# Decode MoBA key scoring: page-at-a-time transposes with a second pair of transposed-key buffers and two more PSUM banks

A Trainium2 kernel in raw Bass, reviewed for correctness before it was run.

## The reference

~~~python
import jax, jax.numpy as jnp
from jax import lax
import numpy as np
D_MODEL = 2048
BATCH = 1
SEQ = 256
DEPTH = 1
DEC_BATCH = 8
DEC_SEQ = 4
PAST_LEN = 1024
PAGE_SIZE = 128
MLSTM_HEADS = 8
MLSTM_DH = 128
MLSTM_W = MLSTM_HEADS * MLSTM_DH
MLSTM_CHUNK = 64
MOBA_HEADS = 8
MOBA_DH = 128
MOBA_W = MOBA_HEADS * MOBA_DH
MOBA_BLOCK = 256
MOBA_TOPK = 3
MOBA_QCHUNK = 32
N_MEM = 256
XATTN_HEADS = 4
XATTN_DH = 128
XATTN_W = XATTN_HEADS * XATTN_DH
D_FF = -(-8 * D_MODEL // (3 * 256)) * 256
NORM_EPS = 1e-6
IN_SPLITS = (MLSTM_W, MLSTM_W, MLSTM_W, MLSTM_W, 2 * MLSTM_HEADS, MOBA_W, MOBA_W, MOBA_W, D_MODEL, D_MODEL)
IN_WIDTH = sum(IN_SPLITS)
IN_OFFSETS = tuple(sum(IN_SPLITS[:i + 1]) for i in range(len(IN_SPLITS) - 1))
kernel_name = 'hybrid_mlstm_moba_xattn_decode_step'
def rms_norm(x, g):
    xf = x.astype(jnp.float32)
    y = xf * lax.rsqrt(jnp.mean(xf * xf, axis=-1, keepdims=True) + NORM_EPS)
    return (y * g.astype(jnp.float32)).astype(x.dtype)
def alibi_slopes(n):
    return jnp.exp2(-8.0 * jnp.arange(1, n + 1, dtype=jnp.float32) / n)
def mlstm_chunkwise(q, k, v, ig, lf, C0, n0, m0):
    B, T, H, DH = q.shape
    L = MLSTM_CHUNK if T % MLSTM_CHUNK == 0 else T
    nc = T // L
    def chunks(a):
        return jnp.moveaxis(a.reshape((B, nc, L) + a.shape[2:]), 1, 0)
    causal = jnp.tril(jnp.ones((L, L), dtype=bool))[None, :, :, None]
    def step(carry, xs):
        C, n, m = carry
        qc, kc, vc, igc, lfc = xs
        b = jnp.cumsum(lfc, axis=1)
        logw = jnp.where(causal, b[:, :, None, :] - b[:, None, :, :] + igc[:, None, :, :], -jnp.inf)
        log_prev = b + m[:, None, :]
        m_t = jnp.maximum(log_prev, jnp.max(logw, axis=2))
        w = jnp.exp(logw - m_t[:, :, None, :])
        w_prev = jnp.exp(log_prev - m_t)
        s = jnp.einsum('bjhd,bshd->bjsh', qc, kc) * w
        num = jnp.einsum('bjsh,bshe->bjhe', s, vc) + w_prev[..., None] * jnp.einsum('bjhd,bhde->bjhe', qc, C)
        den = jnp.sum(s, axis=2) + w_prev * jnp.einsum('bjhd,bhd->bjh', qc, n)
        h = num / jnp.maximum(jnp.abs(den), jnp.exp(-m_t))[..., None]
        m_end = m_t[:, -1]
        w_end = jnp.exp(b[:, -1:] - b + igc - m_end[:, None])
        decay = jnp.exp(b[:, -1] + m - m_end)
        C = decay[..., None, None] * C + jnp.einsum('bsh,bshd,bshe->bhde', w_end, kc, vc)
        n = decay[..., None] * n + jnp.einsum('bsh,bshd->bhd', w_end, kc)
        return (C, n, m_end), h
    (C, n, m), hs = lax.scan(step, (C0, n0, m0), (chunks(q), chunks(k), chunks(v), chunks(ig), chunks(lf)))
    return jnp.moveaxis(hs, 0, 1).reshape(B, T, H, DH), C, n, m
def moba_attention(q, pos, k_all, v_all):
    B, T, H, DH = q.shape
    NB = k_all.shape[1] // MOBA_BLOCK
    kb = k_all.reshape(B, NB, MOBA_BLOCK, H, DH)
    vb = v_all.reshape(B, NB, MOBA_BLOCK, H, DH)
    kbar = jnp.mean(kb, axis=2, dtype=jnp.float32)
    topk = min(MOBA_TOPK, NB)
    slopes = alibi_slopes(H)
    qb = MOBA_QCHUNK if T % MOBA_QCHUNK == 0 else T
    nq = T // qb
    q_chunks = jnp.moveaxis(q.reshape(B, nq, qb, H, DH), 1, 0)
    pos_chunks = pos.reshape(nq, qb)
    b_idx = jnp.arange(B)[:, None, None, None]
    h_idx = jnp.arange(H)[None, None, :, None]
    blk_ids = jnp.arange(NB)
    offs = jnp.arange(MOBA_BLOCK)
    def attend(args):
        qq, pp = args
        own = pp // MOBA_BLOCK
        gate = jnp.einsum('bthd,bnhd->bthn', qq.astype(jnp.float32), kbar)
        past_blk = (blk_ids[None, :] < own[:, None])[None, :, None, :]
        gate = jnp.where(past_blk, gate, -jnp.inf)
        _, top = lax.top_k(gate, topk)
        own_b = jnp.broadcast_to(own[None, :, None, None], (B, qb, H, 1)).astype(top.dtype)
        sel = jnp.concatenate([top, own_b], axis=-1)
        blk_ok = jnp.concatenate([top < own_b, jnp.ones_like(own_b, dtype=bool)], axis=-1)
        kg = kb[b_idx, sel, :, h_idx]
        vg = vb[b_idx, sel, :, h_idx]
        dist = pp[None, :, None, None, None] - (sel[..., None] * MOBA_BLOCK + offs)
        ok = blk_ok[..., None] & (dist >= 0)
        s = (jnp.einsum('bthd,bthnkd->bthnk', qq, kg).astype(jnp.float32)
             - slopes[None, None, :, None, None] * dist.astype(jnp.float32))
        s = jnp.where(ok, s, -jnp.inf)
        p = jax.nn.softmax(s.reshape(B, qb, H, -1), axis=-1).reshape(s.shape)
        return jnp.einsum('bthnk,bthnkd->bthd', p.astype(vg.dtype), vg).astype(q.dtype)
    out = lax.map(attend, (q_chunks, pos_chunks))
    return jnp.moveaxis(out, 0, 1).reshape(B, T, H, DH)
def memory_kv(mem, norm_mem, w_xk, w_xv):
    B, M, _ = mem.shape
    mn = rms_norm(mem, norm_mem)
    return ((mn @ w_xk).reshape(B, M, XATTN_HEADS, XATTN_DH),
            (mn @ w_xv).reshape(B, M, XATTN_HEADS, XATTN_DH))
def cross_attend(xn, mem_k, mem_v, w_xq, w_xo):
    B, T, _ = xn.shape
    q = (xn @ w_xq).reshape(B, T, XATTN_HEADS, XATTN_DH) * (XATTN_DH ** -0.5)
    s = jnp.einsum('bthd,bmhd->bhtm', q, mem_k).astype(jnp.float32)
    p = jax.nn.softmax(s, axis=-1).astype(mem_v.dtype)
    o = jnp.einsum('bhtm,bmhd->bthd', p, mem_v).reshape(B, T, XATTN_W).astype(xn.dtype)
    return o @ w_xo
def decoder_layer(x, pos, C0, n0, m0, past_k, past_v, mem_k, mem_v, W):
    B, T, _ = x.shape
    f32 = jnp.float32
    xn = rms_norm(x, W['norm_mix'])
    q_m, k_m, v_m, o_m, if_pre, q_a, k_a, v_a, g_m, g_a = jnp.split(xn @ W['w_in'], IN_OFFSETS, axis=-1)
    gates = if_pre.astype(f32) + W['b_if'].astype(f32)
    ig = gates[..., :MLSTM_HEADS]
    lf = jax.nn.log_sigmoid(gates[..., MLSTM_HEADS:])
    hm = lambda a: a.reshape(B, T, MLSTM_HEADS, MLSTM_DH).astype(f32)
    h_m, C, n, m = mlstm_chunkwise(hm(q_m), hm(k_m) * (MLSTM_DH ** -0.5), hm(v_m), ig, lf,
                                   C0.astype(f32), n0.astype(f32), m0.astype(f32))
    h_m = (h_m * lax.rsqrt(jnp.mean(h_m * h_m, axis=-1, keepdims=True) + NORM_EPS)
           * W['mh_gain'].astype(f32).reshape(MLSTM_HEADS, MLSTM_DH))
    h_m = (h_m.reshape(B, T, MLSTM_W) * jax.nn.sigmoid(o_m.astype(f32))).astype(x.dtype)
    ha = lambda a: a.reshape(B, T, MOBA_HEADS, MOBA_DH)
    k_a, v_a = ha(k_a), ha(v_a)
    if past_k is None:
        k_all, v_all = k_a, v_a
    else:
        k_all = jnp.concatenate([past_k, k_a.astype(past_k.dtype)], axis=1)
        v_all = jnp.concatenate([past_v, v_a.astype(past_v.dtype)], axis=1)
    pad = (-k_all.shape[1]) % MOBA_BLOCK
    if pad:
        k_all = jnp.pad(k_all, ((0, 0), (0, pad), (0, 0), (0, 0)))
        v_all = jnp.pad(v_all, ((0, 0), (0, pad), (0, 0), (0, 0)))
    h_a = moba_attention(ha(q_a) * (MOBA_DH ** -0.5), pos, k_all, v_all).reshape(B, T, MOBA_W)
    u = jax.nn.sigmoid(g_m) * (h_m @ W['w_proj_m']) + jax.nn.sigmoid(g_a) * (h_a @ W['w_proj_a'])
    x = x + u @ W['w_out']
    x = x + cross_attend(rms_norm(x, W['norm_xattn']), mem_k, mem_v, W['w_xq'], W['w_xo'])
    xf = rms_norm(x, W['norm_ffn'])
    x = x + (jax.nn.silu(xf @ W['w_ffn_gate']) * (xf @ W['w_ffn_up'])) @ W['w_ffn_down']
    return x, k_a, v_a, C, n, m
def setup_inputs(seed: int = 0) -> dict:
    key = jax.random.key(seed)
    ks = iter(jax.random.split(key, 48))
    n_pages = PAST_LEN // PAGE_SIZE
    n_used = DEC_BATCH * n_pages
    n_phys = n_used + max(1, n_used // 4)
    D, L = D_MODEL, DEPTH
    def nrm(shape, scale=1.0):
        return scale * jax.random.normal(next(ks), shape, jnp.float32)
    def gain(n):
        return 1.0 + nrm((L, n), 0.01)
    page_table = jax.random.permutation(next(ks), n_phys)[:n_used].reshape(DEC_BATCH, n_pages).astype(jnp.int32)
    b_if = jnp.concatenate([nrm((L, MLSTM_HEADS), 0.1),
                            jnp.linspace(3.0, 6.0, MLSTM_HEADS, dtype=jnp.float32)[None] + nrm((L, MLSTM_HEADS), 0.1)], axis=-1)
    return {
        'x_prompt': nrm((BATCH, SEQ, D)),
        'x_sample': nrm((DEC_BATCH, DEC_SEQ, D)),
        'cache_k': nrm((L, n_phys, PAGE_SIZE, MOBA_HEADS, MOBA_DH)),
        'cache_v': nrm((L, n_phys, PAGE_SIZE, MOBA_HEADS, MOBA_DH)),
        'cache_mem_k': nrm((L, DEC_BATCH, N_MEM, XATTN_HEADS, XATTN_DH)),
        'cache_mem_v': nrm((L, DEC_BATCH, N_MEM, XATTN_HEADS, XATTN_DH)),
        'state_C': nrm((L, DEC_BATCH, MLSTM_HEADS, MLSTM_DH, MLSTM_DH), 0.5),
        'state_n': 0.5 * jnp.abs(nrm((L, DEC_BATCH, MLSTM_HEADS, MLSTM_DH))),
        'state_m': nrm((L, DEC_BATCH, MLSTM_HEADS)),
        'page_table': page_table,
        'mem_prompt': nrm((BATCH, N_MEM, D)),
        'norm_mix': gain(D),
        'w_in': nrm((L, D, IN_WIDTH), D ** -0.5),
        'b_if': b_if,
        'mh_gain': gain(MLSTM_W),
        'w_proj_m': nrm((L, MLSTM_W, D), MLSTM_W ** -0.5),
        'w_proj_a': nrm((L, MOBA_W, D), MOBA_W ** -0.5),
        'w_out': nrm((L, D, D), D ** -0.5),
        'norm_xattn': gain(D),
        'norm_mem': gain(D),
        'w_xq': nrm((L, D, XATTN_W), D ** -0.5),
        'w_xk': nrm((L, D, XATTN_W), D ** -0.5),
        'w_xv': nrm((L, D, XATTN_W), D ** -0.5),
        'w_xo': nrm((L, XATTN_W, D), XATTN_W ** -0.5),
        'norm_ffn': gain(D),
        'w_ffn_gate': nrm((L, D, D_FF), D ** -0.5),
        'w_ffn_up': nrm((L, D, D_FF), D ** -0.5),
        'w_ffn_down': nrm((L, D_FF, D), D_FF ** -0.5),
        'norm_final': 1.0 + nrm((D,), 0.01),
    }
def reference(x_prompt, x_sample, cache_k, cache_v, cache_mem_k, cache_mem_v, state_C, state_n, state_m,
              page_table, mem_prompt, norm_mix, w_in, b_if, mh_gain, w_proj_m, w_proj_a, w_out,
              norm_xattn, norm_mem, w_xq, w_xk, w_xv, w_xo, norm_ffn, w_ffn_gate, w_ffn_up, w_ffn_down,
              norm_final):
    B, T, _ = x_prompt.shape
    DB, TS, _ = x_sample.shape
    past = page_table.shape[1] * cache_k.shape[2]
    pos_p = jnp.arange(T, dtype=jnp.int32)
    pos_s = past + jnp.arange(TS, dtype=jnp.int32)
    hp, hs = x_prompt, x_sample
    kp_l, vp_l, Cp_l, np_l, mp_l, mkp_l, mvp_l = [], [], [], [], [], [], []
    ks_l, vs_l, Cs_l, ns_l, ms_l = [], [], [], [], []
    for l in range(DEPTH):
        W = dict(norm_mix=norm_mix[l], w_in=w_in[l], b_if=b_if[l], mh_gain=mh_gain[l],
                 w_proj_m=w_proj_m[l], w_proj_a=w_proj_a[l], w_out=w_out[l],
                 norm_xattn=norm_xattn[l], w_xq=w_xq[l], w_xo=w_xo[l],
                 norm_ffn=norm_ffn[l], w_ffn_gate=w_ffn_gate[l], w_ffn_up=w_ffn_up[l],
                 w_ffn_down=w_ffn_down[l])
        mk_p, mv_p = memory_kv(mem_prompt, norm_mem[l], w_xk[l], w_xv[l])
        C0 = jnp.zeros((B, MLSTM_HEADS, MLSTM_DH, MLSTM_DH), jnp.float32)
        n0 = jnp.zeros((B, MLSTM_HEADS, MLSTM_DH), jnp.float32)
        m0 = jnp.zeros((B, MLSTM_HEADS), jnp.float32)
        hp, kp, vp, Cp, n_p, mp = decoder_layer(hp, pos_p, C0, n0, m0, None, None, mk_p, mv_p, W)
        past_k = cache_k[l][page_table].reshape(DB, past, MOBA_HEADS, MOBA_DH)
        past_v = cache_v[l][page_table].reshape(DB, past, MOBA_HEADS, MOBA_DH)
        hs, k_s, v_s, Cs, n_s, ms = decoder_layer(hs, pos_s, state_C[l], state_n[l], state_m[l],
                                                  past_k, past_v, cache_mem_k[l], cache_mem_v[l], W)
        kp_l.append(kp); vp_l.append(vp); Cp_l.append(Cp); np_l.append(n_p); mp_l.append(mp)
        mkp_l.append(mk_p); mvp_l.append(mv_p)
        ks_l.append(k_s); vs_l.append(v_s); Cs_l.append(Cs); ns_l.append(n_s); ms_l.append(ms)
    y_prompt = rms_norm(hp, norm_final)
    y_sample = rms_norm(hs, norm_final)
    k_prompt = jnp.stack(kp_l)
    v_prompt = jnp.stack(vp_l)
    C_prompt = jnp.stack(Cp_l).astype(state_C.dtype)
    n_prompt = jnp.stack(np_l).astype(state_n.dtype)
    m_prompt = jnp.stack(mp_l).astype(state_m.dtype)
    mem_k_prompt = jnp.stack(mkp_l)
    mem_v_prompt = jnp.stack(mvp_l)
    k_sample = jnp.stack(ks_l).astype(cache_k.dtype)
    v_sample = jnp.stack(vs_l).astype(cache_v.dtype)
    C_sample = jnp.stack(Cs_l).astype(state_C.dtype)
    n_sample = jnp.stack(ns_l).astype(state_n.dtype)
    m_sample = jnp.stack(ms_l).astype(state_m.dtype)
    return (y_prompt, y_sample, k_prompt, v_prompt, C_prompt, n_prompt, m_prompt, mem_k_prompt, mem_v_prompt,
            k_sample, v_sample, C_sample, n_sample, m_sample)
_drawn_inputs = setup_inputs
def setup_inputs(seed=0):
    import zlib
    import numpy as np
    out = dict(_drawn_inputs(seed))
    spreads = {}
    factors = {'norm_mix': 3.188,
     'mh_gain': 8.0,
     'norm_xattn': 8.0,
     'norm_mem': 5.703,
     'norm_ffn': 7.738,
     'norm_final': 5.702}
    for name, (base, spread) in spreads.items():
        noise = np.random.default_rng([zlib.crc32(name.encode()), seed]).standard_normal(out[name].shape)
        drawn = base * np.exp(spread * noise) if base else spread * noise
        out[name] = __import__('jax').numpy.asarray(drawn.astype(out[name].dtype))
    for name, factor in factors.items():
        out[name] = (out[name] * factor).astype(out[name].dtype)
    return out
~~~

## The kernel before

This version passed the check below.

Parts that the change does not touch are left out, as marked.

~~~python
import numpy as np
import concourse.bass as bass
from concourse import mybir
from contextlib import ExitStack
F32 = mybir.dt.float32
F32R = mybir.dt.float32r
I32 = mybir.dt.int32
ACT = mybir.ActivationFunctionType
ALU = mybir.AluOpType
AX = mybir.AxisListType.X
ds = bass.ds
P = 128
D = 2048
KT = D // P
TP, NB, TS = 256, 8, 4
NS = NB * TS
NT = TP + NS
H, DH = 8, 128
XH = 4
FF = 5632
PAGES, PAST = 8, 1024
BLOCKS = 4
MEM = 256
FH = FF // P // 2
FU = FH // 2
OWN = NS - TS
NEG = -1e30
EPS = 1e-6
SCALE = float(DH) ** -0.5
W_IF = 4 * H * DH
W_QA = W_IF + 2 * H
W_GM = W_QA + 3 * H * DH
W_GA = W_GM + D
SLOTS = 3
GROUPS = P // NS
UNIT = KT * 256
CONST = dict(ident=128, cadd=384, cdist=384, sadd=32, tri=128, tris=32, lastp=128, lasts=32,
             bmask=8, lastm=8, slopes=8, rank=4)
CW = sum(CONST.values())
def constants():
# ... lines 41 to 70 left out
    return blob, np.tile(dec, (GROUPS, 1))
# ... lines 72 to 110 left out
class Chain:
# ... lines 112 to 124 left out
    def sync(self):
        self.eng.wait_ge(self.sem, self.i * self.per + (self.base + self.k))
def build(nc, a, o):
    N_PHYS = a["cache_k"].shape[1]
# ... lines 129 to 149 left out
    with ctx:
        arena_at = (nc.sbuf_base + 31) // 32 * 32
        top = [arena_at]
        def at(name, shape, offset, dt=F32):
            return nc.alloc_sbuf_tensor_at(name, shape, dt, offset=offset)
        def put(name, shape, dt=F32):
# ... lines 156 to 158 left out
            assert top[0] <= nc.sbuf_usable_end, (name, top[0])
            return at(name, shape, off, dt)
        def sem(name):
            return ctx.enter_context(nc.semaphore(name))
# ... lines 163 to 176 left out
        K = {}
# ... lines 178 to 193 left out
        htmp = put("m_htmp", [P, 2, NT])
        gT = at("m_gT", [16, NT], ha0)
        arow = at("m_arow", [H, 2, NT], ha0)
        gtok = put("m_gtok", [P, 3, 16])
        lf, btok, atok, m0tok, mt = [put(f"m_{n}", [P, 3, H]) for n in ("lf", "b", "a", "m0", "mt")]
# ... lines 199 to 220 left out
        aq, ak, av = [put(f"a_{n}T", [P, 2, NT]) for n in "qkv"]
        pX, pXT = put("a_P", [P, 2, 384]), put("a_PT", [P, 2, 384])
        kst, vst = put("a_kst", [P, 3, 2, P]), put("a_vst", [P, 3, 2, P])
        arm, asum = put("a_max", [P, 2, 2]), put("a_sum", [P, 2, 2])
        atmp = put("a_tmp", [P, 2, TP])
        dtab = put("d_table", [P, PAST + OWN + NS])
        ptab = put("d_pages", [1, NB * PAGES], I32)
        moba_end = top[0]
        top[0] = s0 + 4 * (2 * H * NS + H * P)
        KTb = [put(f"d_KT{n}", [P, 4, P]) for n in range(2)]
        qpad = put("d_qpad", [P, H * (NS + TS)])
        gs, geq, pen = put("d_gate", [P, BLOCKS]), put("d_eq", [P, BLOCKS]), put("d_pen", [P, BLOCKS])
        dmn, dmx, dsum = put("d_min", [P, 1]), put("d_max", [P, 1]), put("d_sum", [P, 1])
        dp_at = top[0]
        DP = put("d_P", [P, PAST + NS])
        PT = at("d_PT", [P, PAGES, P], dp_at)
        PTown = put("d_PT_own", [NS, P])
        hrow = put("d_hrow", [P, 2 * P])
        hsd = put("d_h", [P, H, NS])
        assert top[0] <= s0 + 4 * KT * NT
        top[0] = s0 + 4 * KT * NT
        pm_w = put("w_pm_raw", [P, H * 256])
        assert top[0] <= moba_end - 4 * (PAST + OWN + NS) - 4 * NB * PAGES
        U = at("x_um", [P, KT, NT], xT_at)
        sg = at("x_gates", [P, 2, NT], blob_at + 4 * CONST["ident"])
        assert 2 * NT <= CONST["cadd"] + CONST["cdist"]
        top[0] = s0
        U2 = put("x_u", [P, KT, NT])
        ut = put("x_tmp", [P, NT])
        top[0] = s0
        memT = put("c_memT", [P, KT, MEM])
# ... lines 252 to 258 left out
        mkT, mvT = put("c_mkT", [P, XH, MEM]), put("c_mvT", [P, XH, MEM])
        mKt, mVt = put("c_mKtok", [P, 2, XH * DH]), put("c_mVtok", [P, 2, XH * DH])
        assert top[0] <= behind
        top[0] = free0
        xrow = at("c_rows", [P, 2, XH * DH], free0)
        xP, xPT = put("c_P", [P, XH, 2, MEM]), put("c_PT", [P, XH, 2 * MEM])
        octx = put("c_ctx", [P, XH, NT])
        ctxh, ctxl = put("c_ctx_hi", [P, XH, NT], F32R), put("c_ctx_lo", [P, XH, NT], F32R)
        xmx, xsm = put("c_max", [P, XH, 2]), put("c_sum", [P, XH, 2])
        smx, ssm = put("c_smax", [P, 2]), put("c_ssum", [P, 2])
        xKT = [put(f"c_KT{n}", [P, 4, P]) for n in range(2)]
        assert top[0] <= s0
        top[0] = behind
# ... lines 272 to 283 left out
        B = [ctx.enter_context(nc.psum_tensor(f"bank{b}", [P, 512], F32)) for b in range(8)]
        G = B[0:2]
        PARAMS = 16 * 13
        ML_DVE, MO_DVE = 38, 7
# ... lines 288 to 308 left out
        (a_s1, a_x, a_p, a_pn, a_ptr, a_ptc, a_pv, a_tmp, a_hi, a_lo, a_ktr, a_kc, a_vtr, a_vc, a_ks, a_vs, a_vcp) = sems(
            "a_", "scores x_ready p_ready p_scaled p_transposed pt_copied pv tmp_ready h_hi h_lo k_transposed k_copied "
            "v_transposed v_copied k_stored v_stored v_sample_copied")
        (d_tab, d_pg, d_q, d_tr, d_ss, d_kta, d_ktd, d_sc, d_sm, d_p, d_pn, d_ptr, d_ptc, d_pv, d_va, d_ht, d_h,
         d_hi, d_lo) = sems("d_", "table_in pages_in q_ready k_transposed scores_done k_copied_even k_copied_odd scores_of_batch "
            "exponents_ready p_ready p_scaled p_transposed pt_copied pv "
            "h_rows h_transposed h_ready h_hi h_lo")
        x_u, x_uhi, x_ulo, x_out, x_back = sems("x_", "u_ready u_hi u_lo stored loaded_again")
        kv_landed = [sem(f"pages_landed{r}") for r in range(4)]
        kv_read = [sem(f"pages_read{r}") for r in range(4)]
        pm_landed, pm_read = sems("pm_", "landed read")
        (c_kvt, c_kvc, c_out, c_step, c_pv, c_sc, c_st, c_rows, c_sstep, c_spv, c_ctx, c_chi, c_clo, c_xo) = sems("c_",
# ... lines 321 to 336 left out
        def xo_src(j):
            return raw[p_xo.slot(j // 2)][:].rearrange("p (k c) -> p k c", c=1024)[:, :, (j % 2) * 512:(j % 2) * 512 + 512]
        def ring(r):
            return raw[1 + r // 2][:, (r % 2) * 2 * H * DH:(r % 2 + 1) * 2 * H * DH]
        def pm_src(j):
# ... lines 342 to 345 left out
        x_rows = nc.dram_tensor("x_transposed", [P, KT, NT], F32, kind="Internal").ap()
        @block.sync
        def _(sp):
# ... lines 349 to 393 left out
            def pages(b, r, cache, read_before):
                hold(sp, kv_read[r], read_before)
                for n in range(2):
                    page = sp.value_load(ptab[0:1, ds(b * PAGES + (2 * r + n), 1)], min_val=0, max_val=N_PHYS - 1)
                    sp.dma_start(ring(r)[:, n * H * DH:(n + 1) * H * DH],
                                 cache[0, ds(page, 1)].rearrange("a t h d -> (a t) (h d)")).then_inc(kv_landed[r], 16)
            gm_load(0)
            for r in range(4):
# ... lines 402 to 422 left out
            for r in range(4):
                sp.wait_ge(kv_read[r], 2 * NB)
            pa_load(0)
            with sp.Fori(1, 8) as i:
# ... lines 427 to 527 left out
        def _(act):
# ... lines 529 to 612 left out
            def ml_body(i, gemm, attn):
                for j in range(8):
# ... lines 615 to 618 left out
                    if attn:
                        if j < 2:
                            ml_evac(i - 1, 6 + j)
                        ml_attn(i - 1, j)
                    if not gemm and 0 < j < 3:
                        hi(p_mo, 0, 0, j - 1, src256(p_mo.slot(0), j - 1))
                    if gemm and j == 5:
                        act.wait_ge(m_vtr, i + 1)
                        for hh in range(2):
# ... lines 628 to 671 left out
            def mo_body(i, gemm, attn):
                for j in range(6):
                    if gemm and (attn or j >= 2):
                        hi(p_mo, i, j // 2, j, src256(p_mo.slot(j // 2), j % 2))
                        if j == 2 and not attn:
                            act.wait_ge(m_c0s, 128)
                            act.wait_ge(m_cps, 64)
                            act.wait_ge(outs, 64)
                    if gemm:
                        if j >= 2:
                            mo_evac(i, j - 2)
                    if attn:
                        if j < 2:
                            mo_evac(i - 1, 4 + j)
                        mo_attn(i - 1, j)
                    if gemm and j == 5:
                        wait(act, a_vs, 48 * i)
                        wait(act, a_vcp, i)
                        tok_copy(a_vtr, i + 1, (B[4], B[5]), vst, a_vc)
            mo_body(0, True, False)
            with act.Fori(1, 4) as i:
                mo_body(i, True, True)
            mo_body(4, False, True)
            def k_copies(kts, tr_sem, ss_sem, mine, base, i, parity, copy, between=None):
                for n in range(parity, 16, 2):
                    act.wait_ge(tr_sem, i * 16 + (base + n + 1))
                    act.wait_ge(ss_sem, i * 16 + (base + n + 1))
                    copy(kts[n % 2][:], B[2 + n % 4][:].rearrange("p (h c) -> p h c", c=P)).then_inc(mine, 1)
                    if n == 4 and between:
                        between()
            def a_copy(dst, src):
                return nc.scalar.activation(dst, src, ACT.Copy)
            def gate_evac(ph, i, t):
                act.wait_ge(gemm_done, ph.conv(i, t + 1))
                nc.scalar.activation(sg[:, t, :], G[ph.bank(t)][:, 0:NT], ACT.Exp, scale=-1.0).then_inc(evac_done[ph.bank(t)], 1)
            def pm_hi(b, j):
                act.wait_ge(pm_landed, b * 16 + 16)
                wait(act, gemm_done, p_gm.conv(b, 1 + j))
                nc.scalar.activation(like(wh[p_gm.half(2 + j)], pm_src(j)), pm_src(j), ACT.Copy).then_inc(hi_ready, 1)
            def rows_out(b):
                act.wait_ge(d_pv, b)
                a_copy(hrow[:], B[4][:, 0:2 * P]).then_inc(d_va, 1)
            def d_batch(b, first):
                for j in range(2):
                    hi(p_gm, b, 0, j, src256(p_gm.slot(0), j))
                if not first:
                    rows_out(b)
                for n in range(0, 16, 2):
                    act.wait_ge(d_tr, b * 16 + (n + 1))
                    act.wait_ge(d_ss, b * 16 + (n + 1))
                    a_copy(KTb[0][:], B[2][:].rearrange("p (h c) -> p h c", c=P)).then_inc(d_kta, 1)
                gate_evac(p_gm, b, 0)
                pm_hi(b, 0)
                act.wait_ge(d_sm, b + 1)
                nc.scalar.activation(DP[:], DP[:], ACT.Exp, bias=dmx[:], accum_out=dsum[:]).then_inc(d_p, 1)
                gate_evac(p_gm, b, 1)
                pm_hi(b, 1)
                act.wait_ge(d_ptr, b + 1)
                a_copy(PTown[:], B[4][0:NS, 2 * P:3 * P])
                for q in range(2):
                    last = a_copy(PT[:, 4 * q:4 * q + 4, :], B[2 + q][:].rearrange("p (n c) -> p n c", c=P))
                last.then_inc(d_ptc, 1)
            d_batch(0, True)
            with act.Fori(1, NB) as b:
                d_batch(b, False)
            hi(p_ga, 0, 0, 0, src256(p_ga.slot(0), 0))
            rows_out(NB)
            hi(p_ga, 0, 0, 1, src256(p_ga.slot(0), 1))
            act.wait_ge(d_h, NB + 1)
            a_copy(hah[:, :, TP:NT], hsd[:]).then_inc(d_hi, 1)
            def ga_body(i, first):
                for j in range(2):
                    if not first:
                        hi(p_ga, i, 0, j, src256(p_ga.slot(0), j))
                for j in range(2):
# ... lines 747 to 752 left out
            for q in range(4):
                act.wait_ge(x_u, 4 * q + 5)
                a_copy(xh[:, 4 * q:4 * q + 4, :], U2[:, 4 * q:4 * q + 4, :]).then_inc(x_uhi, 1)
            for j in range(1, 4):
                hi(p_wo, 0, j // 2, j, src256(p_wo.slot(j // 2), j % 2))
            for n in (0, 2, 4, 6):
                act.wait_ge(tp_done, 9 + n + 1)
                t, k4 = n // 4, n % 4
                a_copy(memT[:, 4 * k4:4 * k4 + 4, t * P:(t + 1) * P], B[2 + n % 4][:].rearrange("p (k c) -> p k c", c=P)).then_inc(tp_even, 1)
            with act.Fori(1, 3) as i:
                for j in range(4):
# ... lines 764 to 766 left out
            def mem_evac(t):
                act.wait_ge(gemm_done, p_mem.conv(0, t + 1))
                a_copy((mvT, mkT)[t // 4][:, t % 4, :], G[p_mem.bank(t)][:, 0:MEM]).then_inc(evac_done[p_mem.bank(t)], 1)
            def xq_hi(j):
                hi(p_xq, 0, j // 2, j, src256(p_xq.slot(j // 2), j % 2))
# ... lines 772 to 795 left out
            mem_evac(7)
            for n in range(4):
                act.wait_ge(c_kvt, n + 1)
                a_copy((mVt, mKt)[n // 2][:, n % 2, :], B[2 + n][:]).then_inc(c_kvc, 1)
            for j in range(2, 6):
                if j < 4:
                    xq_hi(j)
                t = j - 2
                act.wait_ge(gemm_done, p_xq.conv(0, t + 1))
                nc.scalar.activation(xq[:, t, :], G[p_xq.bank(t)][:, 0:NT], ACT.Copy, scale=SCALE).then_inc(evac_done[p_xq.bank(t)], 1)
            act.wait_ge(c_step, c_x)
            for h in range(XH):
                for r in range(2):
                    last = nc.scalar.activation(xP[:, h, r, :], xP[:, h, r, :], ACT.Exp, bias=xmx[:, h, r:r + 1], accum_out=xsm[:, h, r:r + 1])
            last.then_inc(c_step, 1)
            k_copies(xKT, d_tr, d_ss, d_kta, 128, 0, 0, a_copy)
            act.wait_ge(c_step, c_ptr)
            for h in range(XH):
                last = a_copy(xPT[:, h, :], B[2 + h][:])
            last.then_inc(c_step, 1)
            act.wait_ge(c_sstep, c_sx)
            for u in range(2):
                last = nc.scalar.activation(xDP[:, u, :], xDP[:, u, :], ACT.Exp, bias=smx[:, u:u + 1], accum_out=ssm[:, u:u + 1])
            last.then_inc(c_sstep, 1)
            act.wait_ge(c_sstep, c_spt)
            a_copy(xPTs[:], B[2][:].rearrange("p (m c) -> p m c", c=P)).then_inc(c_sstep, 1)
            act.wait_ge(c_ctx, 3)
            a_copy(ctxh[:], octx[:]).then_inc(c_chi, 1)
            for j in range(4):
                hi(p_xo, 0, j // 2, j, xo_src(j))
            act.wait_ge(c_xo, 4)
# ... lines 827 to 831 left out
            def up_evac(f, i, t):
                ph = p_up[f]
                act.wait_ge(gemm_done, ph.conv(i, t + 1))
                a_copy(fg[:, t, :], G[ph.bank(t)][:, 0:NT])
                nc.scalar.activation(fe[:, t, :], G[ph.bank(t)][:, 0:NT], ACT.Exp, scale=-1.0).then_inc(evac_done[ph.bank(t)], 1)
            def up_hi(f, i):
                act.wait_ge(f_a, i * 2 + (2 + f * FH))
                a_copy(fah[:, ds(i * 2, 2), :], fa[:]).then_inc(f_hi, 1)
            def up_body(f, i, first):
                for j in range(4):
                    if j or f or not first:
                        hi(p_up[f], i, j // 2, j, src256(p_up[f].slot(j // 2), j % 2))
                    if j == 2 and not first:
                        up_hi(f, i - 1)
                    if j >= 2:
# ... lines 847 to 888 left out
        def _(dve):
# ... lines 890 to 983 left out
            def ml_attn(p, j):
                pair = ds(2 * p, 2)
                if j == 0:
# ... lines 987 to 990 left out
                    for hh in range(2):
                        A = B[4 + hh]
# ... lines 993 to 1040 left out
                if j == 3:
                    dve.wait_ge(m_s3, p + 1)
                    for hh in range(2):
                        N = B[2 + hh]
# ... lines 1045 to 1061 left out
                    dc.sync()
                    nc.vector.tensor_scalar(ss[:], ss[:], 1.0 / DH, EPS, ALU.mult, ALU.add).then_inc(m_ms, 1)
                    c_add(p, 0)
                    vexp_of(1)
# ... lines 1066 to 1130 left out
                    dve.wait_ge(a_hi, p + 1)
                    nc.vector.tensor_tensor(hal[:, pair, 0:TP], atmp[:], hah[:, pair, 0:TP].bitcast(F32), ALU.subtract).then_inc(a_lo, 1)
            def mo_body(i, gemm, attn):
                for j in range(6):
                    if gemm and (attn or j >= 2):
                        lo(p_mo, i, j // 2, j, src256(p_mo.slot(j // 2), j % 2))
                    if attn:
                        mo_attn(i - 1, j)
            mo_body(0, True, False)
            with dve.Fori(1, 4) as i:
                dc.loop(i - 1, MO_DVE)
                mo_body(i, True, True)
            dc.loop(3, MO_DVE)
            mo_body(4, False, True)
            dc.end(4)
            def k_copies(kts, tr_sem, ss_sem, mine, base, i):
                for n in range(1, 16, 2):
                    dve.wait_ge(tr_sem, i * 16 + (base + n + 1))
                    dve.wait_ge(ss_sem, i * 16 + (base + n + 1))
                    nc.vector.tensor_copy(kts[1][:], B[2 + n % 4][:].rearrange("p (h c) -> p h c", c=P)).then_inc(mine, 1)
            def gate_sig(ph, i, t, n):
                for b in range(t, t + n):
                    dve.wait_ge(evac_done[ph.bank(b)], ph.evacs(i, b) + 1)
                dc.run(nc.vector.tensor_scalar(sg[:, t:t + n, :], sg[:, t:t + n, :], 1.0, None, ALU.add))
                dc.sync()
                dc.run(nc.vector.reciprocal(sg[:, t:t + n, :], sg[:, t:t + n, :]))
                dc.sync()
            def pm_lo(b, j):
                dve.wait_ge(hi_ready, p_gm.conv(b, 3 + j))
                nc.vector.tensor_tensor(like(wl[p_gm.half(2 + j)], pm_src(j)), pm_src(j),
                                        like(wh[p_gm.half(2 + j)], pm_src(j)).bitcast(F32), ALU.subtract).then_inc(pm_read, 1)
            def rows_in(b):
                dve.wait_ge(d_ht, b)
                nc.vector.tensor_copy(hsd[:, :, ds(b * TS - TS, TS)],
                                      B[5][:, 0:H * (NS + TS)].rearrange("p (h c) -> p h c", c=NS + TS)[:, :, 0:TS]).then_inc(d_h, 1)
            def d_batch(b, first):
                nc.vector.tensor_copy(qpad[:].rearrange("p (h c) -> p h c", c=NS + TS)[:, :, 0:TS],
                                      qs[:, :, ds(b * TS, TS)]).then_inc(d_q, 1)
                for j in range(2):
                    lo(p_gm, b, 0, j, src256(p_gm.slot(0), j))
                for n in range(1, 16, 2):
                    dve.wait_ge(d_tr, b * 16 + (n + 1))
                    dve.wait_ge(d_ss, b * 16 + (n + 1))
                    nc.vector.tensor_copy(KTb[1][:], B[3][:].rearrange("p (h c) -> p h c", c=P)).then_inc(d_ktd, 1)
                    if n == 5 and not first:
                        rows_in(b)
                dve.wait_ge(d_sc, b + 1)
                for q in range(2):
                    dc.run(nc.vector.reduce_sum(gs[:, 2 * q:2 * q + 2], B[6 + q][:].rearrange("p (n c) -> p n c", c=256), AX))
                dc.sync()
                dc.run(nc.vector.tensor_reduce(dmn[:], gs[:], AX, ALU.min))
                dc.sync()
                dc.run(nc.vector.scalar_tensor_tensor(geq[:], gs[:], dmn[:], K["rank"], ALU.is_equal, ALU.mult))
                dc.sync()
                dc.run(nc.vector.reduce_max(dmx[:], geq[:], AX))
                dc.sync()
                dc.run(nc.vector.tensor_scalar(pen[:], geq[:], dmx[:], NEG, ALU.is_equal, ALU.mult))
                dc.sync()
                for n in range(BLOCKS):
                    dc.run(nc.vector.scalar_tensor_tensor(DP[:, n * 256:(n + 1) * 256], B[6 + n // 2][:, (n % 2) * 256:(n % 2) * 256 + 256],
                                                          pen[:, n:n + 1], dtab[:, n * 256:(n + 1) * 256], ALU.add, ALU.add))
# ... lines 1192 to 1212 left out
            dve.wait_ge(d_tab, 16)
            dc.run(nc.vector.memset(qpad[:], 0.0))
            dc.sync()
            nc.vector.engine_nop().then_inc(d_h, 1)
            dve.wait_ge(x_out, 16)
            d_batch(0, True)
            D_DVE = 15
# ... lines 1220 to 1223 left out
            lo(p_ga, 0, 0, 0, src256(p_ga.slot(0), 0))
            rows_in(NB)
            lo(p_ga, 0, 0, 1, src256(p_ga.slot(0), 1))
            dve.wait_ge(d_hi, 1)
# ... lines 1228 to 1230 left out
            def ga_tail(i, j):
# ... lines 1232 to 1236 left out
                nc.vector.engine_nop().then_inc(evac_done[p_ga.bank(2 + j)], 1)
            def ga_body(i, first):
                for j in range(2):
                    if not first:
                        lo(p_ga, i, 0, j, src256(p_ga.slot(0), j))
                        ga_tail(i - 1, j)
# ... lines 1243 to 1259 left out
            def add_to_x(ph, i, t, conv, m):
                dve.wait_ge(gemm_done, ph.conv(i, conv + 1))
                nc.vector.tensor_tensor(xT[:, m, :], xT[:, m, :], G[ph.bank(t)][:, 0:NT].unsqueeze(1), ALU.add).then_inc(evac_done[ph.bank(t)], 1)
            def wo_body(i, first):
                for j in range(4):
                    if j or not first:
                        lo(p_wo, i, j // 2, j, src256(p_wo.slot(j // 2), j % 2))
                    if j >= 2:
                        add_to_x(p_wo, i, j - 2, j - 2, ds(i * 4 + (j - 2), 1))
                    elif not first:
                        add_to_x(p_wo, i - 1, j + 2, j + 2, ds(i * 4 + (j - 2), 1))
            wo_body(0, True)
# ... lines 1272 to 1309 left out
            for j in range(1, 4):
                xq_lo(j)
            for b in range(2):
                dve.wait_ge(evac_done[b], p_up[0].evacs(0, (b + p_up[0].tile0) % 2))
            dc.run(nc.vector.memset(xqpad[:], 0.0))
            dc.sync()
            dve.wait_ge(c_step, c_s)
            for h in range(XH):
                dc.run(nc.vector.tensor_copy(xP[:, h, :, :], B[2 + h][:].rearrange("p (r c) -> p r c", c=MEM)))
            dc.sync()
            nc.vector.tensor_copy(xqpad[:].rearrange("p b (h c) -> p b h c", c=NS + TS)[:, :, :, 0:TS],
                                  xq[:, :, TP:NT].rearrange("p h (b t) -> p b h t", t=TS)).then_inc(d_q, 1)
            dc.run(nc.vector.reduce_max(xmx[:], xP[:], AX))
            dc.sync()
            nc.vector.tensor_scalar(xmx[:], xmx[:], -1.0, None, ALU.mult).then_inc(c_step, 1)
            k_copies(xKT, d_tr, d_ss, d_ktd, 128, 0)
            dve.wait_ge(c_step, c_p)
            dc.run(nc.vector.reciprocal(xsm[:], xsm[:]))
            dc.sync()
            nc.vector.tensor_tensor(xP[:], xP[:], xsm[:].unsqueeze(3).broadcast_to([P, XH, 2, MEM]), ALU.mult).then_inc(c_step, 1)
            dve.wait_ge(c_sc, 1)
            dc.run(nc.vector.tensor_copy(xDP[:], B[6][:].rearrange("p (u c) -> p u c", c=MEM)))
            dc.sync()
            dc.run(nc.vector.reduce_max(smx[:], xDP[:], AX))
            dc.sync()
            nc.vector.tensor_scalar(smx[:], smx[:], -1.0, None, ALU.mult).then_inc(c_sstep, 1)
            dve.wait_ge(c_sstep, c_sp)
            dc.run(nc.vector.reciprocal(ssm[:], ssm[:]))
            dc.sync()
            nc.vector.tensor_tensor(xDP[:], xDP[:], ssm[:].unsqueeze(2).broadcast_to([P, 2, MEM]), ALU.mult).then_inc(c_sstep, 1)
            for q in range(2):
# ... lines 1341 to 1380 left out
            def up_lo(f, i):
                dve.wait_ge(f_hi, i + (1 + f * (FH // 2)))
                nc.vector.tensor_tensor(fal[:, ds(i * 2, 2), :], fa[:], fah[:, ds(i * 2, 2), :].bitcast(F32), ALU.subtract).then_inc(f_lo, 1)
            def up_body(f, i, first):
                for j in range(4):
                    if j < 2 and not first:
                        up_mul(f, i - 1, j)
                    if j or not first:
                        lo(p_up[f], i, j // 2, j, src256(p_up[f].slot(j // 2), j % 2))
                    if j >= 2:
                        up_sig(f, i, j - 2)
                    if j == 2 and not first:
                        up_lo(f, i - 1)
                if not first:
                    dve.wait_ge(f_lo, i + f * (FH // 2))
            for f in range(2):
# ... lines 1397 to 1405 left out
                up_lo(f, FH // 2 - 1)
                def dn_body(i, first):
                    for j in range(4):
                        if j or not first:
                            lo(ph, i, j // 2, j, src256(ph.slot(j // 2), j % 2)[:, 0:FU])
                        if j < 2 and not first:
                            add_to_x(ph, i - 1, j, j + 2, ds(i * 2 + (j - 2), 1))
                dn_body(0, True)
# ... lines 1414 to 1426 left out
            def y_copy(i):
                dve.wait_ge(y_t, i + 1)
                for t in range(3):
                    rows_ = (P, P, NS)[t]
                    nc.vector.tensor_tensor(yout[0:rows_, t, ds(i * 256, 256)], B[2 + t][0:rows_, 0:256],
                                            gbc[0:rows_, ds(i * 256, 256)], ALU.mult).then_inc(y_ev, 1)
            def y_body(i, copy):
                for j in range(4):
                    lo(ph, i, j // 2, j, src256(ph.slot(j // 2), j % 2)[:, 0:FU])
# ... lines 1436 to 1469 left out
        def _(pe):
# ... lines 1471 to 1541 left out
            def ml_attn(p, j):
# ... lines 1543 to 1573 left out
                if j == 3:
                    pe.wait_ge(m_swt, 2 * p + 2)
                    pe.wait_ge(m_kw, p + 1)
                    for hh in range(2):
                        N = B[2 + hh]
# ... lines 1579 to 1604 left out
            def ml_body(i, gemm, attn):
                for j in range(8):
# ... lines 1607 to 1610 left out
                    if not gemm and j in (3, 5):
                        tile(p_mo, 0, 0, j // 2 - 1, j // 2 - 1)
                    if gemm and j == 4:
                        pe.wait_ge(evac_done[p_ml.bank(0)], p_ml.evacs(i, 0) + 1)
                        pe.wait_ge(evac_done[p_ml.bank(1)], p_ml.evacs(i, 1) + 1)
# ... lines 1616 to 1651 left out
            def mo_body(i, gemm, attn):
                for j in range(6):
                    if attn:
                        mo_attn(i - 1, j)
                    if gemm and (attn or j >= 2):
                        tile(p_mo, i, j // 2, j, j)
                    if gemm and j == 4:
                        pe.wait_ge(evac_done[p_mo.bank(0)], p_mo.evacs(i, 0) + 1)
                        pe.wait_ge(evac_done[p_mo.bank(1)], p_mo.evacs(i, 1) + 1)
# ... lines 1661 to 1664 left out
            mo_body(4, False, True)
            def k_scores(ph, i, count, kts, base, src, score, between=None):
                for n in range(17):
                    if between and n in (4, 9):
                        between[n // 9]()
                    if n < 16:
                        if n % 8 == 0:
                            pe.wait_ge(landed[ph.slot(n // 8)], ph.landed(i, n // 8))
                        for m in range(4):
                            last = tr(B[2 + n % 4][:, m * P:(m + 1) * P], src(n, m))
                        last.then_inc(d_tr, 1)
                    if n:
                        pe.wait_ge((d_kta, d_ktd)[(n - 1) % 2], count * 8 + (base // 2 + (n - 1) // 2 + 1))
                        for m in range(4):
                            last = score(n - 1, m, kts[(n - 1) % 2][:, m, :])
                            if m == 0 and n % 8 == 0:
                                last.then_inc(slot_read[ph.slot((n - 1) // 8)], 1)
                        last.then_inc(d_ss, 1)
            pe.wait_ge(d_tab, 16)
            pe.wait_ge(a_vcp, 4)
            pe.wait_ge(evac_done[p_mo.bank(5)], p_mo.evacs(3, 5) + 1)
            pe.wait_ge(a_kc, 4)
            pe.drain().then_inc(d_ss, 2)
            def half_tile(ph, i, j, rh, rl, read, at_least):
                half, out, bank = ph.half(2 + j), G[ph.bank(2 + j)][:, 0:NT], ph.bank(2 + j)
# ... lines 1690 to 1693 left out
                    mm(out, wh[half][:, k, :], rl[:, k, :], start=False, stop=False)
                pe.wait_ge(read, at_least)
                for k in range(H):
                    last = mm(out, wl[half][:, k, :], rh[:, k, :], start=False, stop=k == H - 1)
                last.then_inc(gemm_done, 1)
            def rows_t(b):
                pe.wait_ge(d_va, b)
                for j in range(2):
                    last = tr(B[5][:, j * P:(j + 1) * P], hrow[:, j * P:(j + 1) * P])
                last.then_inc(d_ht, 1)
            def d_batch(b, first):
                tile(p_gm, b, 0, 0, 0)
                if not first:
                    rows_t(b)
                pe.wait_ge(d_q, b + 1)
                for n in range(17):
                    if n < 16:
                        r, page = n // 4, n // 2 % 2
                        if n % 4 == 0:
                            pe.wait_ge(kv_landed[r], b * 64 + 32)
                        for m in range(4):
                            c = page * H * DH + (4 * (n % 2) + m) * DH
                            last = tr(B[2 + n % 2][:, m * P:(m + 1) * P], ring(r)[:, c:c + DH])
                        last.then_inc(d_tr, 1)
                    if n:
                        pe.wait_ge((d_kta, d_ktd)[(n - 1) % 2], b * 8 + ((n - 1) // 2 + 1))
                        page = (n - 1) // 2
                        for m in range(4):
                            h = 4 * ((n - 1) % 2) + m
                            last = one(B[6 + page // 4][m * NS:(m + 1) * NS, (page % 4) * P:(page % 4 + 1) * P],
                                       qpad[:, h * NS:(h + 1) * NS], KTb[(n - 1) % 2][:, m, :], start=h < GROUPS, stop=h >= GROUPS)
                            if m == 0 and n % 4 == 0:
                                last.then_inc(kv_read[n // 4 - 1], 1)
                        last.then_inc(d_ss, 1)
                pe.wait_ge(d_h, b + 1)
                for h in range(H):
                    m = h % GROUPS
                    last = one(B[5][m * NS:(m + 1) * NS, 256:256 + NS], qpad[:, h * NS:(h + 1) * NS], ks[:, h, :],
                               start=h < GROUPS, stop=h >= GROUPS)
                last.then_inc(d_sc, 1)
                tile(p_gm, b, 0, 1, 1)
                half_tile(p_gm, b, 0, hmh, hml, pm_read, b * 2 + 1)
                hold(pe, d_pn, b + 1)
                for n in range(PAGES):
                    tr(B[2 + n // 4][:, (n % 4) * P:(n % 4 + 1) * P], DP[:, n * P:(n + 1) * P])
                tr(B[4][0:NS, 2 * P:3 * P], DP[:, PAST:PAST + NS]).then_inc(d_ptr, 1)
                half_tile(p_gm, b, 1, hmh, hml, pm_read, b * 2 + 2)
                pe.wait_ge(d_ptc, b + 1)
                out = [B[4][m * NS:(m + 1) * NS, 0:2 * P].rearrange("r (j d) -> r j d", d=P) for m in range(GROUPS)]
                own = Vs[:].rearrange("s (j m) d -> s m j d", m=GROUPS)
                for r in range(4):
                    pe.wait_ge(kv_landed[r], b * 64 + 64)
                    for n in range(2):
                        val = ring(r)[:, n * H * DH:(n + 1) * H * DH].rearrange("p (j m d) -> p m j d", m=GROUPS, d=P)
                        for m in range(GROUPS):
                            last = one(out[m], PT[:, 2 * r + n, m * NS:(m + 1) * NS], val[:, m], start=r == 0 and n == 0, stop=False)
                    last.then_inc(kv_read[r], 1)
                for m in range(GROUPS):
                    last = one(out[m], PTown[:, m * NS:(m + 1) * NS], own[:, m], start=False)
                last.then_inc(d_pv, 1)
            d_batch(0, True)
            with pe.Fori(1, NB) as b:
                d_batch(b, False)
            def ga_body(i, first):
                for j in range(2):
                    tile(p_ga, i, 0, j, j)
                    if first and not j:
                        rows_t(NB)
                if first:
                    pe.wait_ge(d_lo, 1)
                for j in range(2):
# ... lines 1765 to 1809 left out
            def xsrc(n, m):
                c = (2 * m + n // XH % 2) * XH * DH + n % XH * DH
                return raw[p_xk.slot(n // 8)][:, c:c + DH]
            def xscore(n, m, kt):
                u, h = n // 8, n % XH
                c = u * MEM + n // XH % 2 * P
                return one(B[6][m * NS:(m + 1) * NS, c:c + P], xqpad[:, 4 * u + m, h * NS:(h + 1) * NS], kt, start=h == 0, stop=h == XH - 1)
            pe.wait_ge(d_q, NB + 1)
            k_scores(p_xk, 0, 0, xKT, 128, xsrc, xscore)
            pe.drain().then_inc(c_sc, 1)
            pe.wait_ge(c_step, c_pn)
# ... lines 1821 to 1875 left out
            for f in range(2):
# ... lines 1877 to 1883 left out
                ph = p_dn[f]
                def dn_tile(i, j, first):
                    u, t, half = j // 2, j % 2, ph.half(j)
                    if first and j % 2 == 0:
# ... lines 1888 to 1925 left out
OUTS = dict(
# ... lines 1927 to 1931 left out
def kernel(**inputs):
# ... lines 1933 to 1937 left out
    for name, x in list(inputs.items()) + [("blob", blob), ("dec", dec)]:
        x = np.ascontiguousarray(x)
        arrays[f"{name}_dram"] = x
        a[name] = nc.dram_tensor(f"{name}_dram", x.shape, mybir.dt.from_np(x.dtype), kind="ExternalInput").ap()
    for name, shape in OUTS.items():
        o[name] = nc.dram_tensor(f"out_{name}_dram", shape, F32, kind="ExternalOutput").ap()
# ... lines 1944 to 1947 left out
~~~

## The change

The decode scoring loop handled half a page per step, so TensorE waited often on the copies of transposed keys out of PSUM. It now handles a whole page of eight heads per step. Even pages go through banks 2 and 3 into `KTb`, and odd pages go through banks 4 and 5 into `KTb2`, which borrows the score buffer `DP` while that buffer is idle. The rows of the previous batch are collected before the key copies so that bank 5 is free, and the counts on `d_ss` are rebased here and in the later cross-attention pass.

~~~diff
--- before.py
+++ after.py
@@ -232,8 +232,9 @@
         gs, geq, pen = put("d_gate", [P, BLOCKS]), put("d_eq", [P, BLOCKS]), put("d_pen", [P, BLOCKS])
         dmn, dmx, dsum = put("d_min", [P, 1]), put("d_max", [P, 1]), put("d_sum", [P, 1])
         dp_at = top[0]
         DP = put("d_P", [P, PAST + NS])
+        KTb2 = [at(f"d_KT2{n}", [P, 4, P], dp_at + n * 4 * 4 * P) for n in range(2)]
         PT = at("d_PT", [P, PAGES, P], dp_at)
         PTown = put("d_PT_own", [NS, P])
         hrow = put("d_hrow", [P, 2 * P])
         hsd = put("d_h", [P, H, NS])
@@ -691,15 +692,13 @@
             mo_body(0, True, False)
             with act.Fori(1, 4) as i:
                 mo_body(i, True, True)
             mo_body(4, False, True)
-            def k_copies(kts, tr_sem, ss_sem, mine, base, i, parity, copy, between=None):
+            def k_copies(kts, tr_sem, ss_sem, mine, base, i, parity, copy, ss_base):
                 for n in range(parity, 16, 2):
                     act.wait_ge(tr_sem, i * 16 + (base + n + 1))
-                    act.wait_ge(ss_sem, i * 16 + (base + n + 1))
+                    act.wait_ge(ss_sem, i * 16 + (ss_base + n + 1))
                     copy(kts[n % 2][:], B[2 + n % 4][:].rearrange("p (h c) -> p h c", c=P)).then_inc(mine, 1)
-                    if n == 4 and between:
-                        between()
             def a_copy(dst, src):
                 return nc.scalar.activation(dst, src, ACT.Copy)
             def gate_evac(ph, i, t):
                 act.wait_ge(gemm_done, ph.conv(i, t + 1))
@@ -715,12 +714,12 @@
                 for j in range(2):
                     hi(p_gm, b, 0, j, src256(p_gm.slot(0), j))
                 if not first:
                     rows_out(b)
-                for n in range(0, 16, 2):
-                    act.wait_ge(d_tr, b * 16 + (n + 1))
-                    act.wait_ge(d_ss, b * 16 + (n + 1))
-                    a_copy(KTb[0][:], B[2][:].rearrange("p (h c) -> p h c", c=P)).then_inc(d_kta, 1)
+                for n in range(PAGES):
+                    act.wait_ge(d_tr, b * 16 + (2 * n + 1))
+                    act.wait_ge(d_ss, b * PAGES + (n + 1))
+                    a_copy((KTb, KTb2)[n % 2][0][:], B[2 + 2 * (n % 2)][:].rearrange("p (h c) -> p h c", c=P)).then_inc(d_kta, 1)
                 gate_evac(p_gm, b, 0)
                 pm_hi(b, 0)
                 act.wait_ge(d_sm, b + 1)
                 nc.scalar.activation(DP[:], DP[:], ACT.Exp, bias=dmx[:], accum_out=dsum[:]).then_inc(d_p, 1)
@@ -807,9 +806,9 @@
             for h in range(XH):
                 for r in range(2):
                     last = nc.scalar.activation(xP[:, h, r, :], xP[:, h, r, :], ACT.Exp, bias=xmx[:, h, r:r + 1], accum_out=xsm[:, h, r:r + 1])
             last.then_inc(c_step, 1)
-            k_copies(xKT, d_tr, d_ss, d_kta, 128, 0, 0, a_copy)
+            k_copies(xKT, d_tr, d_ss, d_kta, 128, 0, 0, a_copy, 64)
             act.wait_ge(c_step, c_ptr)
             for h in range(XH):
                 last = a_copy(xPT[:, h, :], B[2 + h][:])
             last.then_inc(c_step, 1)
@@ -1142,12 +1141,12 @@
                 mo_body(i, True, True)
             dc.loop(3, MO_DVE)
             mo_body(4, False, True)
             dc.end(4)
-            def k_copies(kts, tr_sem, ss_sem, mine, base, i):
+            def k_copies(kts, tr_sem, ss_sem, mine, base, i, ss_base):
                 for n in range(1, 16, 2):
                     dve.wait_ge(tr_sem, i * 16 + (base + n + 1))
-                    dve.wait_ge(ss_sem, i * 16 + (base + n + 1))
+                    dve.wait_ge(ss_sem, i * 16 + (ss_base + n + 1))
                     nc.vector.tensor_copy(kts[1][:], B[2 + n % 4][:].rearrange("p (h c) -> p h c", c=P)).then_inc(mine, 1)
             def gate_sig(ph, i, t, n):
                 for b in range(t, t + n):
                     dve.wait_ge(evac_done[ph.bank(b)], ph.evacs(i, b) + 1)
@@ -1167,14 +1166,14 @@
                 nc.vector.tensor_copy(qpad[:].rearrange("p (h c) -> p h c", c=NS + TS)[:, :, 0:TS],
                                       qs[:, :, ds(b * TS, TS)]).then_inc(d_q, 1)
                 for j in range(2):
                     lo(p_gm, b, 0, j, src256(p_gm.slot(0), j))
-                for n in range(1, 16, 2):
-                    dve.wait_ge(d_tr, b * 16 + (n + 1))
-                    dve.wait_ge(d_ss, b * 16 + (n + 1))
-                    nc.vector.tensor_copy(KTb[1][:], B[3][:].rearrange("p (h c) -> p h c", c=P)).then_inc(d_ktd, 1)
-                    if n == 5 and not first:
-                        rows_in(b)
+                if not first:
+                    rows_in(b)
+                for n in range(PAGES):
+                    dve.wait_ge(d_tr, b * 16 + (2 * n + 2))
+                    dve.wait_ge(d_ss, b * PAGES + (n + 1))
+                    nc.vector.tensor_copy((KTb, KTb2)[n % 2][1][:], B[3 + 2 * (n % 2)][:].rearrange("p (h c) -> p h c", c=P)).then_inc(d_ktd, 1)
                 dve.wait_ge(d_sc, b + 1)
                 for q in range(2):
                     dc.run(nc.vector.reduce_sum(gs[:, 2 * q:2 * q + 2], B[6 + q][:].rearrange("p (n c) -> p n c", c=256), AX))
                 dc.sync()
@@ -1321,9 +1320,9 @@
                                   xq[:, :, TP:NT].rearrange("p h (b t) -> p b h t", t=TS)).then_inc(d_q, 1)
             dc.run(nc.vector.reduce_max(xmx[:], xP[:], AX))
             dc.sync()
             nc.vector.tensor_scalar(xmx[:], xmx[:], -1.0, None, ALU.mult).then_inc(c_step, 1)
-            k_copies(xKT, d_tr, d_ss, d_ktd, 128, 0)
+            k_copies(xKT, d_tr, d_ss, d_ktd, 128, 0, ss_base=64)
             dve.wait_ge(c_step, c_p)
             dc.run(nc.vector.reciprocal(xsm[:], xsm[:]))
             dc.sync()
             nc.vector.tensor_tensor(xP[:], xP[:], xsm[:].unsqueeze(3).broadcast_to([P, XH, 2, MEM]), ALU.mult).then_inc(c_step, 1)
@@ -1705,26 +1704,29 @@
                 tile(p_gm, b, 0, 0, 0)
                 if not first:
                     rows_t(b)
                 pe.wait_ge(d_q, b + 1)
-                for n in range(17):
-                    if n < 16:
-                        r, page = n // 4, n // 2 % 2
-                        if n % 4 == 0:
-                            pe.wait_ge(kv_landed[r], b * 64 + 32)
-                        for m in range(4):
-                            c = page * H * DH + (4 * (n % 2) + m) * DH
-                            last = tr(B[2 + n % 2][:, m * P:(m + 1) * P], ring(r)[:, c:c + DH])
-                        last.then_inc(d_tr, 1)
+                for n in range(PAGES + 1):
+                    if n == 1:
+                        pe.wait_ge(d_h, b + 1)
+                    if n < PAGES:
+                        if n % 2 == 0:
+                            pe.wait_ge(kv_landed[n // 2], b * 64 + 32)
+                        for h in range(H):
+                            c = n % 2 * H * DH + h * DH
+                            last = tr(B[2 + 2 * (n % 2) + h // 4][:, h % 4 * P:(h % 4 + 1) * P], ring(n // 2)[:, c:c + DH])
+                            if h % 4 == 3:
+                                last.then_inc(d_tr, 1)
                     if n:
-                        pe.wait_ge((d_kta, d_ktd)[(n - 1) % 2], b * 8 + ((n - 1) // 2 + 1))
-                        page = (n - 1) // 2
-                        for m in range(4):
-                            h = 4 * ((n - 1) % 2) + m
+                        page, kt = n - 1, (KTb, KTb2)[(n - 1) % 2]
+                        pe.wait_ge(d_kta, b * 8 + n)
+                        pe.wait_ge(d_ktd, b * 8 + n)
+                        for h in range(H):
+                            m = h % GROUPS
                             last = one(B[6 + page // 4][m * NS:(m + 1) * NS, (page % 4) * P:(page % 4 + 1) * P],
-                                       qpad[:, h * NS:(h + 1) * NS], KTb[(n - 1) % 2][:, m, :], start=h < GROUPS, stop=h >= GROUPS)
-                            if m == 0 and n % 4 == 0:
-                                last.then_inc(kv_read[n // 4 - 1], 1)
+                                       qpad[:, h * NS:(h + 1) * NS], kt[h // 4][:, m, :], start=h < GROUPS, stop=h >= GROUPS)
+                            if h == 0 and n % 2 == 0:
+                                last.then_inc(kv_read[n // 2 - 1], 1)
                         last.then_inc(d_ss, 1)
                 pe.wait_ge(d_h, b + 1)
                 for h in range(H):
                     m = h % GROUPS
~~~

## The check

The check is the build for the chip, then a run in the instruction-level simulator with its race detector on. The run must end, and the outputs must be finite and agree with the reference within bounds. The ways it can end:

A. it passes
B. a data race: two accesses to the same memory (SBUF, PSUM or DRAM) that nothing orders, a PSUM bank conflict among them
C. a semaphore race: a wait that different increments can meet, or an increment or clear that is not ordered with a wait and can change what the wait sees
D. deadlock or hang: instructions wait on each other for ever, whether the build finds the cycle, the simulator stops, or the run times out
E. NaN or inf turns up in an output or on the way
F. wrong values: finite, but they differ from the reference by more than the check allows
G. a read of memory that was never written or still holds another tile's data, or an access out of bounds
H. the build refuses the kernel: no space, an operand or instruction that the hardware rules do not allow, or a check of the builder such as low-precision accumulation
I. the chip stops the program with an error

## The review, before the run

**Overlay of `KTb2` on `DP`/`PT` (most risk).** `KTb2` covers floats 0 to 1023 at `dp_at`: two tensors of 512 floats, the second 2048 bytes on. `PT` has the same extent, and `DP` has 1056 floats.
- Same batch: DVE writes `DP` only after `dve.wait_ge(d_sc, b + 1)`. PE posts `d_sc` after the last page's scores, which waited on `d_kta` and `d_ktd` at `b * 8 + 8`. All writes and reads of `KTb2` are therefore finished.
- Next batch: the first write of `KTb2` waits for `d_tr` at `b * 16 + 3` (ACT) or `+ 4` (DVE). PE issues those transposes after the PV matmuls that read `PT`. PE had also waited on `d_pn` and `d_ptc`, so earlier DVE and ACT writes there are ordered too.
- Batch 0: by the visible sizes, the space held `av` and `pX`. Their last readers are PE transposes, which precede `d_tr`. The DMA-stored `kst` and `vst` appear to lie higher.

**Banks 4 and 5.**
- `B[4]` held PV rows, which `rows_out` reads. `rows_t` waits on `d_va` before the page loop. Its `PTown` columns are covered by `d_ptc`.
- `B[5]` held the transposed rows. PE now has `pe.wait_ge(d_h, b + 1)` at `n == 1`, and DVE posts that value in `rows_in(b)`. The old own-key scores in columns 256 to 287 were read before `d_pn`.
- At batch 0, `d_h >= 1` comes from a DVE nop after all of MoBA. DVE has by then waited on `a_hi` for the last pair, which brings in ACT's earlier PSUM reads. This leans on omitted `mo_attn` code and deserves the least trust.
- Reuse inside a batch: page n overwrites the bank pair of page n-2. PE waited for both copies of page n-2 in step n-1. Own scores and `PTown` come after page 7's copies.

**Deadlock.** `rows_in(b)` now precedes every DVE key copy. It needs `d_ht`, which PE posts in `rows_t(b)` before any page. That needs `d_va` from ACT, which needs the previous batch's `d_pv`. Neither the two `hi` nor the two `lo` conversions need this batch's pages, so no cycle forms. Batch 0 skips `rows_in` and is let through by the nop.

**Counts.**
- `d_tr`: two per page, 16 per batch, 128 in all. ACT waits for `2n+1` and DVE for `2n+2`, matching the increments after heads 3 and 7. The later base of 128 still holds.
- `d_ss`: 2 from the drain, then one per page. Reusing page n's buffer needs page n-2 scored, which is `2 + 8b + (n-1) = 8b + n + 1`, exactly the wait. For n = 0 the previous batch has reached `8b + 2`.
- After eight batches `d_ss` is 66. Cross-attention copy n needs `66 + n - 1 = 64 + n + 1`, so `ss_base` 64 is right on ACT and DVE.
- `d_kta` and `d_ktd`: eight each per batch, 64 in all. `k_scores` still uses `base // 2 = 64`.
- `kv_read`: one K release per ring at n = 2, 4, 6 and 8, after both pages of the ring were transposed. The V release is unchanged.
- `dc`: the moved and rewritten instructions are not `dc.run`, so `D_DVE = 15` holds.

**Indices and layout.** Page n is in `ring(n // 2)` at `n % 2 * H * DH + h * DH`. Head h goes to bank `2 + 2 * (n % 2) + h // 4`, column block `h % 4`. ACT copies the lower four heads and DVE the upper four. PE reads `kt[h // 4][:, m, :]` with `m = h % 4`, the same product as before.

**Accumulation flags.** Heads 0 to 3 start the four quadrants of a page and heads 4 to 7 add to them. No other group opens between them in that bank and quadrant. As the Trainium skill's PSUM page says, a start clears bits and leaves data, so finished pages in the bank survive.

**Build and numerics.** The tensor names are unique, no operand shape changes, and the summation order is the same. Both visible `k_copies` calls match the new signatures. An omitted wait on the old `d_ss` counts would hang, but none is visible.

Chances: A 0.87, B 0.05, C 0.01, D 0.03, E 0.005, F 0.015, G 0.01, H 0.01, I 0.00.

Forecast: A.

## The result

The version passed the check. It also gave the right result on a Trainium2 chip.

## Why

The version passed the simulator check and gave the right result on the chip. No run is shown with any part left out, so what follows rests on the code. Every broken variant named below was not run.

**`KTb2` over `DP` and `PT`.** `KTb2` takes 1024 floats from `dp_at`, the same bytes as `PT` and the first 1024 of `DP`. Three handovers keep the uses apart.
- Keys to scores: PE waits `pe.wait_ge(d_kta, b * 8 + n)` and the matching `d_ktd` up to n = 8, issues the last scores, then posts `d_sc`. DVE writes `DP` only after `dve.wait_ge(d_sc, b + 1)`.
- Scores to `PT`: ACT fills `PT` after `act.wait_ge(d_ptr, b + 1)`, when PE has finished reading `DP`.
- `PT` to the next batch's keys: the first copies into `KTb2` wait for `d_tr` at 16b + 3 on ACT and 16b + 4 on DVE. PE issues those transposes after the PV matmuls that read `PT`. The Trainium skill's TensorE page says matmuls complete in program order, so the later count also covers the earlier reads.

**Bank 5.** Odd pages now put heads 4 to 7 in `B[5]`, where `rows_t` leaves the previous batch's rows for DVE. The new wait at `n == 1`, `pe.wait_ge(d_h, b + 1)`, covers this. One nop plus one `rows_in` for each of batches 1 to b makes exactly b + 1. With only the old wait after the loop, page 1 could overwrite rows that DVE was still reading.

The move of `rows_in(b)` belongs to the same step. PE's `d_h` wait at `n == 1` stands before page 1's transposes. Had `rows_in` stayed behind several of DVE's copies, DVE would first have waited for `d_tr` counts from page 1 or later. PE would then wait for `d_h` and DVE for `d_tr`, for ever.

**Bank 4.** ACT reads the PV rows in `rows_out` and posts `d_va`. PE waits for that in `rows_t(b)` before the page loop. The transposed own-key probabilities in the upper columns are read before `d_ptc`, on which PE waits before PV.

**Reuse inside a batch.** Page n overwrites the banks of page n - 2, and PE waited for both copies of that page in step n - 1. On the SBUF side, `d_ss` starts at 2 and rises by one a page. The wait for 8b + n + 1 therefore means that page n - 2 has been scored. Across the batch edge, page 0 needs 8(b + 1) + 1 = 8b + 9, which is page 6 of batch b. Page 1 needs 8b + 10, which is page 7.

**The rebased count.** Eight batches leave `d_ss` at 2 + 64 = 66, where the old loop left 130. Cross-attention now passes `ss_base` 64, so the `d_ss` waits of its copies n = 0 and n = 1 pass at once and that of n = 2 needs one new score. `d_tr` still ends at 128 and `d_kta` and `d_ktd` at 64, so their bases rightly stay.

Had the 128 been kept for `d_ss`, ACT would wait for 129 before the copy that raises `d_kta` to 65. PE's first score in `k_scores` comes after its wait for that 65. No score could then raise `d_ss` above 66, and both would stop.

**Ring release.** `kv_read[n // 2 - 1]` rises at n = 2, 4, 6 and 8, after both pages of the ring were transposed. That is one K and one V release per batch, which meets the final `2 * NB`.

**Not settled.** What the overlay held during MoBA prefill, and how batch 0 is ordered after it, depends partly on omitted lines. The passing runs support that ordering without showing which line provides it. No timing is shown, so nothing says whether the change is faster.

## On a chip

The Trainium skill's PSUM page says that a collision on one bank and quadrant raises an error on the chip and mostly gives wrong data to a colliding read. Here the chip run gave the right result, which is consistent with the semaphore order in the code but does not prove it for every timing.

## The review in hindsight

The forecast A was right. Two steps decided it. The first was the count on `d_ss`: "2 + 8b + (n-1) = 8b + n + 1, exactly the wait", carried on to 66 at the end and `ss_base` 64. The second was pairing the new `d_h` wait with the earlier `rows_in(b)`, checked both for overwriting bank 5 and for a cycle.

The review also followed the overlay through all three tenants of the bytes, including the batch edge.

One step was thinner than it reads. "By the visible sizes, the space held `av` and `pX`" assumes where `aq` begins, which no printed line fixes. The review did mark batch 0 as the place deserving least trust. On the batch edge of `d_ss` it gave, rightly, the count on which the previous batch ends; that the waits for 8b + 9 and 8b + 10 protect the buffers of pages 6 and 7 was left to the general formula.

## What to carry to other kernels

When a loop's step size changes, recount every semaphore it raises and follow the new final value into each later phase that uses the same semaphore with a fixed base. When a scratch bank or buffer gains a new tenant, name the last reader of each old tenant and the wait that covers it, across the trip edge as well as inside a trip. When a wait moves earlier on one engine, check that the matching increment on the other engine does not sit behind work which that wait now holds back.
